# A change to a kernel

A Trainium2 kernel in Tile for eight cores. Each change is traced through the code before it is run; then its result is given, and at the end why.

## The inputs

From the reference program:

~~~python
D_MODEL = 1024
BATCH = 1
SEQ = 512
DEPTH = 2
GRID_W = 64
CTX_LEN = 256
N_MIXERS = 3
EPS = 1e-6
POOL_WINDOWS = (2, 4, 8, 16)
POOL_GROUPS = 4
POOL_GW = D_MODEL // POOL_GROUPS
HEAD_DIM = 128
N_HEADS = D_MODEL // HEAD_DIM
N_KV_HEADS = N_HEADS // 2
QKV_WIDTH = (N_HEADS + 2 * N_KV_HEADS) * HEAD_DIM
ROPE_BASE = 10000.0
Q_BLOCK = 128
CHUNK = 128
GMLP_HALF = 2 * D_MODEL
GMLP_GROUPS = 8
GMLP_GW = GMLP_HALF // GMLP_GROUPS
D_FF = 4 * D_MODEL
kernel_name = "hybrid_pool_gqa_gmlp_dit_block"
_drawn_inputs = setup_float32
def setup_float32(seed: int = 0) -> dict:
    key = jax.random.key(0)
    ks = jax.random.split(key, 24)
    f32 = jnp.float32
    D = D_MODEL
    nP, nA, nG = n_layers_of(0), n_layers_of(1), n_layers_of(2)
    def nrm(k, shape, s):
        return jax.random.normal(k, shape, f32) * s
    return {
        "x": nrm(ks[0], (BATCH, SEQ, D), 1.0),
        "c": nrm(ks[1], (BATCH, D), 1.0),
        "ctx": nrm(ks[2], (BATCH, CTX_LEN, D), 1.0),
        "c_ctx": nrm(ks[3], (D,), 1.0),
        "ada_w": nrm(ks[4], (DEPTH, D, 6 * D), 0.5 * D ** -0.5),
        "ada_b": nrm(ks[5], (DEPTH, 6 * D), 0.02),
        "norm_g": 1.0 + nrm(ks[6], (DEPTH, 2, D), 0.02),
        "mlp_w1": nrm(ks[7], (DEPTH, D, D_FF), D ** -0.5),
        "mlp_w2": nrm(ks[8], (DEPTH, D_FF, D), D_FF ** -0.5),
        "pool_w": nrm(ks[9], (nP, POOL_GROUPS, POOL_GW, POOL_GW), POOL_GW ** -0.5),
        "pool_scale": 1.0 + nrm(ks[10], (nP, D), 0.02),
        "attn_w_qkv": nrm(ks[11], (nA, D, QKV_WIDTH), D ** -0.5),
        "attn_w_o": nrm(ks[12], (nA, N_HEADS * HEAD_DIM, D), (N_HEADS * HEAD_DIM) ** -0.5),
        "attn_q_g": 1.0 + nrm(ks[13], (nA, HEAD_DIM), 0.02),
        "attn_k_g": 1.0 + nrm(ks[14], (nA, HEAD_DIM), 0.02),
        "gm_w_in": nrm(ks[15], (nG, D, 2 * GMLP_HALF), D ** -0.5),
        "gm_ln_g": 1.0 + nrm(ks[16], (nG, GMLP_HALF), 0.02),
        "gm_ln_b": nrm(ks[17], (nG, GMLP_HALF), 0.02),
        "gm_ws": nrm(ks[18], (nG, GMLP_GROUPS, CHUNK, CHUNK), CHUNK ** -0.5),
        "gm_bs": nrm(ks[19], (nG, GMLP_GROUPS, CHUNK), 0.02),
        "gm_w_out": nrm(ks[20], (nG, GMLP_HALF, D), GMLP_HALF ** -0.5),
        "final_g": 1.0 + nrm(ks[21], (D,), 0.02),
    }
def setup_float32(seed=0):
    import zlib
    import numpy as np
    out = dict(_drawn_inputs(seed))
    spreads = {}
    factors = {'ctx': 5.938,
     'norm_g': 4.136,
     'pool_scale': 8.0,
     'attn_q_g': 26.809,
     'attn_k_g': 28.134,
     'final_g': 7.471}
    for name, (base, spread) in spreads.items():
        noise = np.random.default_rng([zlib.crc32(name.encode()), seed]).standard_normal(out[name].shape)
        drawn = base * np.exp(spread * noise) if base else spread * noise
        out[name] = __import__('jax').numpy.asarray(drawn.astype(out[name].dtype))
    for name, factor in factors.items():
        out[name] = (out[name] * factor).astype(out[name].dtype)
    return out
def setup_inputs():
    return {k: jnp.asarray(v).astype(jnp.bfloat16) for k, v in setup_float32(0).items()}
~~~

## The kernel

This version passes the check below. Parts that the changes do not touch are left out, as marked.

~~~python
import numpy as np
import concourse.bass as bass
from concourse import mybir
from concourse.expressions import smax, smin
from concourse.masks import make_identity
F32 = mybir.dt.float32
BF16 = mybir.dt.bfloat16
F16 = mybir.dt.float16
ALU = mybir.AluOpType
# ... lines 10 to 16 stand in the diff
    return {
        "ada_w": (None, None, X),
        "ada_b": (None, X),
        "mlp_w1": (None, None, X),
        "mlp_w2": (None, X, None),
        "attn_w_o": (None, X, None),
    }
def pool_table():
    tab = np.zeros((8, 128, 5, 96), np.float32)
    for core in range(8):
        for length, own, halo, row0, col0 in ((512, 64, 80, 0, 0), (256, 32, 48, 80, 64)):
            start = min(max(own * core - 8, 0), length - halo)
            for i in range(own):
                pos = own * core + i
                for g, win in enumerate(WINDOWS):
                    lo, hi = max(pos - win // 2, 0), min(pos + win - win // 2, length)
# ... lines 33 to 48 left out
def kernel(tc, ins, outs):
# ... lines 50 to 59 left out
    ):
        VAR = (0, 0, 1)
        def psum(name):
            return pp.tile([128, 512], F32, name=name, tag="one")
        def psum2(name):
            return pp2.tile([128, 2, 512], F32, name=name, tag="two")
        def kt(ps, n):
            return ps[:, 0 : 8 * n].rearrange("p (k t) -> p k t", k=8)
        def const(shape, dt, name, tag=None):
            return cp.tile(shape, dt, name=name, **({"tag": tag} if tag else {}))
# ... lines 70 to 84 stand in the diff
        wo = const([128, 1024], BF16, "wo")
        rtab = const([128, 1152], F16, "rtab")
        poolw = const([128, 4, 2, 256], BF16, "poolw")
        idb = const([128, 128], BF16, "idb")
        idh = const([128, 128], F16, "idh")
# ... lines 90 to 95 stand in the diff
        xt = const([128, 1024], BF16, "xt")
        ptab = const([128, 5, 96], F16, "ptab")
        def rsqrt_eps(dst, src):
            nc.scalar.activation(dst, src, ACT.Ln, bias=epst[:])
            nc.scalar.activation(dst, dst, ACT.Exp, scale=-0.5)
        with (
            tc.collective(replica_groups=[list(range(8))], shared_outs=shared, sems=SEMS) as cc,
            tc.manual_schedule(),
        ):
            sems = list(cc.sems)
            def bcast(dst, src, **kw):
                sem = sems.pop(0)
                inc = cc.remote_dma_broadcast_einops(dst, src, remote_sem=sem, **kw)
                return lambda full: cc.wait_inc(sem, inc, acquire=[full])
            def gather(dst, src):
                bcast(dst[:].rearrange("p r k t -> p r (k t)"), src[:].rearrange("p k t -> p (k t)"),
                      repeat="R p f -> S p R f")(dst[:])
            def scatter(dst, src):
                bcast(dst[:], src[:].rearrange("p s d t -> p s (d t)"), rearrange="R p S f -> S p R f")(dst[:])
            def gate(t):
                nc.gpsimd.memset(t, 0.0)
            vecsrc = lambda ap: ap.rearrange("(a b) -> a b", b=128)
            adasrc = [ins["ada_w"][l, :, :].rearrange("(k p) n -> p k n", p=128) for l in range(2)]
            nc.scalar.dma_start(out=S1[0:8, :], in_=vecsrc(ins["c"][0, :]))
            nc.scalar.dma_start(out=S1[8:16, :], in_=vecsrc(ins["c_ctx"][:]))
            nc.scalar.preload_act_table_set("natural_log_exp_and_others")
            for kk in range(3):
# ... lines 123 to 132 stand in the diff
            nc.gpsimd.dma_start(out=xt[0:80, :], in_=ins["x"][0, bass.ds(s_lat, 80), :])
            nc.gpsimd.dma_start(out=xt[80:128, :], in_=ins["ctx"][0, bass.ds(s_ctx, 48), :])
            nc.gpsimd.dma_start(out=adaw[0][:, 6:8, :], in_=adasrc[0][:, 6:8, :])
            nc.gpsimd.dma_start(out=ptab[:].rearrange("p a b -> p (a b)"), in_=ptab_d[bass.ds(pid * 128, 128), :])
            nc.gpsimd.dma_start(out=poolw[:], in_=ins["pool_w"][0, :, :, :].rearrange("g (k p) d -> p g k d", p=128))
            pc = pp.tile([128, 16], BF16, name="pc", tag="one")
# ... lines 139 to 162 left out
            def ada_out(l, ps):
# ... lines 164 to 168 left out
                nc.vector.tensor_tensor(
                    md[:], tmp[:], vec[:, 6 * l : 6 * l + 6].unsqueeze(2).broadcast_to((128, 6, 2)), ALU.add
                )
                bcast(
                    mods[l][:].rearrange("p (r j) v -> p r (j v)", r=8), md[:].rearrange("p j v -> p (j v)"),
                    repeat="R p f -> S p R f",
# ... lines 175 to 181 stand in the diff
            rsqrt_eps(rx[:], ssx[:])
            vec = const([128, 52], F32, "vec")
# ... lines 184 to 186 left out
            qg, kg, fg = vec3[:, 0:1], vec3[:, 1:2], vec3[:, 2:10]
            pv = pp.tile([128, 52], BF16, name="pv", tag="one")
            nc.tensor.transpose(pv[:], S2[:], idb[0:52, 0:52])
            nc.vector.tensor_copy(vec[:], pv[:])
            ada_mm(0, pa0, (3,))
# ... lines 192 to 198 stand in the diff
                nc.tensor.matmul(
                    pxT[:, k // 4, 96 * (k % 4) : 96 * (k % 4) + 96],
                    xt[:, 128 * k : 128 * k + 128], ptab[:, 4, :], start=True, stop=True,
                )
            xT = const([128, 8, 96], F32, "xT")
# ... lines 204 to 213 left out
            def warm(n, w=512):
                ps = psum("warm")
                for _ in range(n):
                    nc.tensor.matmul(ps[:, 0:w], idb[:], xn[:, 0:w], start=True, stop=True)
            warm(3, 256)
            def chunk(l, q):
                return mods[l][:, 8 * q : 8 * q + 8, :]
# ... lines 221 to 226 left out
            def ch(sc, var, n):
                return sc[:, :, var : var + 1].broadcast_to((128, 8, n))
            def vmul(dst, a, b):
                nc.vector.tensor_tensor(dst, a, b, ALU.mult)
# ... lines 231 to 265 stand in the diff
            ppv = ppT[:, :, 0:384].rearrange("p a (b t) -> p a b t", t=96)
            pT = [None] * 4
            py = [None] * 4
            PART = ((0, 16, 0), (16, 32, 0), (32, 64, 0), (64, 96, 1))
            def pool_scale(s):
                lo, hi, var = PART[s]
# ... lines 272 to 290 left out
            vmul(Gp[:], chunk(0, 2), psc.unsqueeze(2).broadcast_to((128, 8, 2)))
            A1 = gscale(0, 1, 4, "A1")
# ... lines 293 to 299 stand in the diff
            c0[0].residual(py[0])
            c0[0].stat()
            warm(2)
            pool_scale(2)
            c0[1].residual(py[1])
            c0[0].finish()
# ... lines 306 to 329 left out
            wqkv = const([128, 8, 3, 128], BF16, "wqkv", "aw0")
# ... lines 331 to 361 left out
            def mlp0(s, hooks):
# ... lines 363 to 369 left out
                for f in range(4 if s else 0):
                    ps = psum("pz")
                    pvw = ps[:, 0:256].rearrange("p (r t) -> p r t", r=8)
# ... lines 373 to 381 left out
                part = rp.tile([128, 8, 8, 32], BF16, name="part", tag="part")
                for dt in range(8):
                    ps = psum("po")
                    for f in range(4):
                        nc.tensor.matmul(
# ... lines 387 to 401 stand in the diff
                ada_mm(1, pa1v, (0, 1, 2, 3))
                ada_out(1, pa1v)
            def ada1_scales():
# ... lines 405 to 412 stand in the diff
                    nc.vector.tensor_scalar(fdiag[:, k, :], idb[:], fg[:, k : k + 1], None, ALU.mult)
            def rope_consts():
                pg = pp.tile([128, 10], BF16, name="pg", tag="one")
                nc.tensor.transpose(pg[:], S3[:], idb[0:10, 0:10])
                nc.vector.tensor_copy(vec3[:], pg[:])
                for i, g in enumerate((qg, kg)):
# ... lines 419 to 438 left out
            mlp0(2, {
                ("f", 2): rope_consts,
                ("f", 3): lambda: c1[1].residual(reduce_pe(rcv[1], "01", 32)),
                ("d", 2): lambda: c1[1].stat(),
                ("d", 3): lambda: c1[1].finish(),
                ("d", 4): lambda: fdiags(0, 4),
                ("d", 5): lambda: fdiags(4, 8),
# ... lines 446 to 471 stand in the diff
                vmul(xh[:], ps[:, 0:256], rs[:])
                return xh
            def rope_mm(i, s, xh):
                pr = psum("pr")
                nc.tensor.matmul(pr[:, 0:256], rotm[i][:], xh[:], start=True, stop=True)
                t1 = rp.tile([128, 256], F32, name="t1", tag="t1")
                nc.gpsimd.tensor_mul(t1[:], xh[:], cosm[i][:, 256 * s : 256 * s + 256])
                return pr, t1
            def rope_add(i, s, prt, dst):
                pr, t1 = prt
                t2 = rp.tile([128, 256], F32, name="t2", tag="t2")
                vmul(t2[:], pr[:, 0:256], rtab[:, 512 + 256 * s : 768 + 256 * s])
                three = lambda t: t.rearrange("p (r u t) -> p r u t", r=8, u=2)
                if i:
                    vadd(dst, t1[:], t2[:])
                else:
# ... lines 488 to 496 stand in the diff
                for i in range(2):
                    nc.tensor.transpose(pt[:, i, :], vT[:, 128 * i : 128 * i + 128], idb[:])
                nc.scalar.activation(V[:, 2 * s : 2 * s + 2, :], pt[:], ACT.Copy)
# ... lines 500 to 541 stand in the diff
                        sc[:, lo:hi], qT[t // 2][:, 128 * (t % 2) : 128 * (t % 2) + 128], kT[:, lo:hi],
                        start=True, stop=True,
                    )
            def sctile():
                return psum2("sc")[:].rearrange("p a b -> p (a b)")
# ... lines 547 to 564 stand in the diff
            def negmax(t):
                nm = rp.tile([128, 1], F32, name="nm", tag="nm")
                rowmax(nm[:], sc[t][:, 0:768])
                return nm[:]
# ... lines 569 to 578 stand in the diff
                nc.vector.reciprocal(rsm[:], sm[:])
# ... lines 580 to 593 stand in the diff
                    if half and not act:
                        nc.vector.tensor_copy(dst, pt[:, 0:384])
                    else:
                        nc.scalar.activation(dst, pt[:, 0:384], ACT.Copy)
                return pTs
            def attend(t, pTs):
                po = psum("poT")
                for kk in range(6):
                    nc.tensor.matmul(po[:, 0:128], V[:, kk], pTs[:, kk], start=kk == 0, stop=kk == 5)
# ... lines 603 to 615 stand in the diff
                    ps = psum("pw")
                    for i in range(4):
                        dt = 4 * half + i
                        nc.tensor.matmul(
# ... lines 620 to 642 stand in the diff
            def phase2(t, z, hooks=((), ())):
                if t < 3:
                    part = rp.tile([128, 8, 8, 16], BF16, name="parto", tag="parto")
                for half in range(2):
                    ps = psum("po1")
                    for i in range(4):
# ... lines 649 to 663 stand in the diff
                    for fn in hooks[half]:
                        fn()
            class Last:
                def __init__(self, t):
                    self.t = t
                def reduce(self):
                    self.red = reduce_pe(rcv1[self.t], f"1{self.t}", 16)
                def half_red(self, h):
                    self.red = psum2("red13")[:, 0, 0:64]
                    for r in range(8):
                        nc.tensor.matmul(self.red, idb[:], rcv1[3 + h][:, r, :], start=r == 0, stop=r == 7)
# ... lines 675 to 686 stand in the diff
                        self.potw, self.ssp = [psum(f"potw{i}") for i in range(2)], psum2("ssf")[:, 0, :]
                    q = 32 * h
# ... lines 689 to 700 left out
                def wide_finish(self):
                    t = self.t
                    rs = rp.tile([64, 1], F32, name="rsg", tag="rsg")
# ... lines 704 to 708 left out
                    dst = out[0, :, :].rearrange("(r s p) f -> s p r f", s=4, p=16)[t]
                    for q, eng in ((0, nc.sync), (32, nc.scalar if t == 3 else nc.sync)):
                        part = finv[t][:, :, 16 * q : 16 * q + 512]
                        bcast(part, ot[q : q + 16], repeat="R p f -> S p R f")(part)
                        eng.dma_start(out=dst[:, :, 16 * q : 16 * q + 512], in_=part)
                def turn(self, i):
                    self.pot.append(psum(f"pot{i}"))
                    for k in range(4):
                        nc.tensor.matmul(
                            self.pot[i][0:16, 128 * k : 128 * k + 128],
# ... lines 719 to 732 stand in the diff
                    self.pot = []
                    self.turn(0)
                    for k in range(8):
                        nc.tensor.matmul(ps[:, 0:1], self.sq[:, k, :], ones[:, 0:1], start=k == 0, stop=k == 7)
                    self.turn(1)
                    rs = rp.tile([16, 1], F32, name="rsf", tag="rsf")
                    nc.scalar.activation(rs[:], ps[:, 0:1], ACT.Ln, bias=epst[0:16])
                    nc.scalar.activation(rs[:], rs[:], ACT.Exp, scale=-0.5)
                    self.rs = rs
                def store(self):
# ... lines 743 to 746 left out
                    dst = out[0, :, :].rearrange("(r s p) f -> s p r f", s=4, p=16)[t]
                    bcast(finv[t], ot, repeat="R p f -> S p R f")(finv[t])
                    nc.sync.dma_start(out=dst, in_=finv[t])
# ... lines 750 to 752 left out
                    nc.gpsimd.memset(t[:], 0.0)
# ... lines 754 to 819 stand in the diff
            last[2].reduce()
            last[2].residual()
            last[3].half_red(0)
            last[3].half_residual(0)
# ... lines 824 to 833 left out
~~~

## The check

Each version is built for the chip and then run in the instruction-level simulator with its race detector on. The run must end, and the outputs must be finite and agree with the reference within bounds. A version can fail by a data race, a semaphore race, a deadlock, NaN or inf, wrong values, a read of memory that it has not written, or a refusal by the build. The simulator fills memory that was never written with NaN and refuses most reads of bytes that still belong to an earlier tile. Tile gives a tile its slot at its first write; tiles of one tag take their slots in the order in which the code first writes them, while other ready work may be reordered; a deadlock over slots is found when the kernel is built. The race detector takes semaphore waits and drains, with what follows from them, as order. Queue order serves between TensorE's matmuls and transposes, except in the row-tile case below; on another engine it does not order a compute instruction's write after an earlier compute instruction's read, whatever the distance. It also counts as data races, when nothing orders them, two engines on one PSUM bank and 32-partition quadrant, reads included; two matmuls from different row tiles of one tiling mode into one bank and quadrant; and two Pool instructions in which different Q7 cores both read or both write the same 16 partitions, the cores being counted from each operand's start partition. A wait on an engine's compute instruction covers its earlier compute instructions. Most reads of SBUF or PSUM bytes last written under another tensor's name are refused, padding included.

## Change 1, to the kernel above

~~~diff
--- before.py
+++ after.py
@@ -10,7 +10,7 @@
 ACT = mybir.ActivationFunctionType
 AX = mybir.AxisListType
 EPS = 1e-6
-SEMS = 31
+SEMS = 36
 WINDOWS = (2, 4, 8, 16)
 def input_shard_spec():
     X = ("core_a", "core_b", "hbm")
@@ -70,15 +70,17 @@
         mods = [const([128, 48, 2], F32, f"mods{l}") for l in range(2)]
         m_all = [const([128, 8, 8, 16], F16, f"m0_all{s}") for s in range(2)]
         m_all += [const([128, 8, 8, 32], F16, f"m0_all{s}") for s in (2, 3)]
-        m1_all = [const([128, 8, 8, 16], F16, f"m1_all{t}") for t in range(4)]
-        a_all = [const([128, 8, 8, 32], F16, f"a_all{s}") for s in range(3)]
+        m1_all = [const([128, 8, 8, 16], BF16, f"m1_all{t}") for t in range(4)]
+        a_all = [const([128, 8, 8, 32], F16 if s < 2 else BF16, f"a_all{s}") for s in range(3)]
+        sta = const([128, 8, 64], F32, "sta")
+        st1 = [const([128, 8, 40], F32, f"st1{t}") for t in range(4)]
         rcv = [const([128, 8, 256], BF16, f"rcv{s}") for s in range(3)]
         rcvo = [const([128, 8, 128], BF16, f"rcvo{t}") for t in range(4)]
         rcv1 = [const([128, 8, 128], BF16, f"rcv1{t}") for t in range(3)]
         rcv1 += [const([128, 8, 64], BF16, f"rcv13{h}") for h in range(2)]
         fin = const([112, 8, 1024], BF16, "fin")
         finv = [fin[32 * t : 32 * t + 16] for t in range(4)]
-        shared = [t[:] for t in (*mods, *m_all, *m1_all, *a_all, *rcv, *rcvo, *rcv1)] + finv
+        shared = [t[:] for t in (*mods, *m_all, *m1_all, *a_all, sta, *st1, *rcv, *rcvo, *rcv1)] + finv
         adaw = [const([128, 8, 768], BF16, f"adaw{l}", f"aw{l}") for l in range(2)]
         w1 = [const([128, 8, 512], BF16, "w1_0", "wa")]
         w2 = [const([128, 4, 1024], BF16, "w2_0", "wb")]
@@ -90,6 +92,9 @@
         ones = const([128, 128], BF16, "ones")
         ones_h = const([128, 128], BF16, "ones_h")
         epst = const([128, 1], F32, "epst")
+        lneps = const([128, 1], F32, "lneps")
+        idf = const([128, 128], F32, "idf")
+        one_row = const([1, 128], BF16, "one_row")
         S1 = const([16, 128], BF16, "S1")
         S2 = const([52, 128], BF16, "S2")
         S3 = const([10, 128], BF16, "S3")
@@ -123,10 +128,13 @@
                 nc.sync.dma_start(out=adaw[0][:, 2 * kk : 2 * kk + 2, :], in_=adasrc[0][:, 2 * kk : 2 * kk + 2, :])
             nc.scalar.dma_start(out=S2[0:12, :], in_=ins["ada_b"][:, :].rearrange("l (a b) -> (l a) b", b=128))
             nc.vector.memset(epst[:], EPS)
+            nc.vector.memset(lneps[:], float(np.log(EPS)))
             nc.vector.memset(ones[:], 1.0 / 1024)
             nc.vector.memset(ones_h[:], 1.0 / 128)
+            nc.vector.memset(one_row[:], 1.0)
             make_identity(nc, idb[:])
             nc.vector.tensor_copy(idh[:], idb[:])
+            nc.vector.tensor_copy(idf[:], idb[:])
             pid = nc.gpsimd.partition_id()
             s_lat = smin(smax(pid * 64 - 8, 0), 432)
             s_ctx = smin(smax(pid * 32 - 8, 0), 208)
@@ -175,7 +183,7 @@
                 )(mods[l][:])
             pa0 = psum("pa0")
             ada_mm(0, pa0, (0, 1, 2))
-            scr = wp.tile([128, 1024], BF16, name="scr")
+            scr = wp.tile([128, 1024], BF16, name="scr", tag="scr")
             ssx = wp.tile([128, 1], F32, name="ssx")
             nc.scalar.activation(scr[:], xt[:], ACT.Square, scale=1.0 / 32, accum_out=ssx[:])
             rx = wp.tile([128, 1], F32, name="rx")
@@ -192,7 +200,7 @@
             ada_out(0, pa0)
             gate(w1[0][0:1, 0, 0:1])
             nc.sync.dma_start(out=w1[0][:], in_=ins["mlp_w1"][0, :, :].rearrange("(k p) n -> p k n", p=128))
-            xn = wp.tile([128, 1024], F16, name="xn")
+            xn = wp.tile([128, 1024], F16, name="xn", tag="scr")
             nc.vector.tensor_scalar(xn[:], xt[:], rx[:], None, ALU.mult)
             pxT = psum2("pxT")
             for k in range(8):
@@ -231,35 +239,67 @@
             def vadd(dst, a, b):
                 nc.vector.tensor_tensor(dst, a, b, ALU.add)
             class Chain:
-                def __init__(self, n, var, name, G, h_prev, A, B, dst, h=None):
+                def __init__(self, n, var, name, h_prev, A, dst, G=None, B=None, h=None, st=None, pe=False):
                     self.n, self.var, self.name, self.G, self.h_prev = n, var, name, G, h_prev
-                    self.A, self.B, self.dst = A, B, dst
+                    self.A, self.B, self.dst, self.st, self.pe = A, B, dst, st, pe
                     self.h = h if h is not None else const([128, 8, n], F32, f"h{name}")[:]
                 def residual(self, ps):
                     n = self.n
-                    vmul(self.h, kt(ps, n), ch(self.G, self.var, n))
-                    vadd(self.h, self.h, self.h_prev)
+                    src = self.h
+                    if self.pe:
+                        src = kt(ps, n)
+                    elif self.G is not None:
+                        vmul(self.h, kt(ps, n), ch(self.G, self.var, n))
+                        vadd(self.h, self.h, self.h_prev)
+                    else:
+                        vadd(self.h, kt(ps, n), self.h_prev)
                     self.sq = rp.tile([128, 8, n], BF16, name="sq", tag=f"sq{n}")
-                    nc.scalar.activation(self.sq[:], self.h, ACT.Square)
-                    self.u = rp.tile([128, 8, n], F32, name="u", tag=f"u{n}")
-                    vmul(self.u[:], self.h, ch(self.A, self.var, n))
+                    if self.st is not None:
+                        u = rp.tile([128, 8, n], BF16, name="m", tag=f"m{n}")
+                        vmul(u[:], src, ch(self.A, self.var, n))
+                        gather(self.dst, u)
+                        nc.scalar.activation(self.sq[:], src, ACT.Square)
+                    else:
+                        nc.scalar.activation(self.sq[:], src, ACT.Square)
+                        self.u = rp.tile([128, 8, n], F32, name="u", tag=f"u{n}")
+                        vmul(self.u[:], src, ch(self.A, self.var, n))
+                    if self.pe and self.var == 0:
+                        nc.scalar.activation(self.h, src, ACT.Copy)
                 def stat(self):
                     n = self.n
                     ps = psum(f"ss{self.name}")
                     for k in range(8):
                         nc.tensor.matmul(ps[:, 0:n], ones[:], self.sq[:, k, :], start=k == 0, stop=k == 7)
                     self.rs = rp.tile([128, n], F32, name="rs", tag=f"rs{n}")
-                    rsqrt_eps(self.rs[:], ps[:, 0:n])
+                    if self.st is None:
+                        return rsqrt_eps(self.rs[:], ps[:, 0:n])
+                    st = rp.tile([128, self.st.shape[2]], F32, name="st", tag=f"st{n}")
+                    nc.scalar.activation(self.rs[:], ps[:, 0:n], ACT.Ln, bias=epst[:])
+                    if self.var:
+                        nc.scalar.activation(st[:, 0:n], self.rs[:], ACT.Exp, scale=-0.5)
+                        nc.scalar.activation(st[:, n : 3 * n // 2].bitcast(BF16), self.rs[:], ACT.Exp, scale=0.5)
+                        nc.scalar.activation(st[:, 3 * n // 2 : 2 * n].bitcast(BF16), self.rs[:], ACT.Exp, bias=lneps[:])
+                    else:
+                        nc.scalar.activation(st[:, 2 * n : 5 * n // 2].bitcast(BF16), self.rs[:], ACT.Exp, scale=0.5)
+                        nc.scalar.activation(
+                            st[:, 0 : 2 * n].rearrange("p (a t) -> p a t", a=2),
+                            self.rs[:].unsqueeze(1).broadcast_to((128, 2, n)), ACT.Exp, scale=-0.5,
+                        )
+                    bcast(self.st[:], st[:], repeat="R p f -> S p R f")(self.st[:])
                 def finish(self):
                     n = self.n
                     m = rp.tile([128, 8, n], F16, name="m", tag=f"m{n}")
                     vmul(self.u[:], self.u[:], self.rs[:].unsqueeze(1).broadcast_to((128, 8, n)))
                     vadd(m[:], self.u[:], ch(self.B, self.var, n))
                     gather(self.dst, m)
-            def reduce_pe(buf, name, n):
+            def reduce_pe(buf, name, n, prev=None):
                 ps = psum(f"red{name}")
+                if prev is not None:
+                    nc.tensor.matmul(kt(ps, n), idf[:], prev, start=True, stop=False)
                 for r in range(8):
-                    nc.tensor.matmul(ps[:, 0 : 8 * n], idb[:], buf[:, r, :], start=r == 0, stop=r == 7)
+                    nc.tensor.matmul(
+                        ps[:, 0 : 8 * n], idb[:], buf[:, r, :], start=r == 0 and prev is None, stop=r == 7
+                    )
                 return ps
             A0 = gscale(0, 0, 1, "A0")
             Gp = const([128, 8, 2], F32, "Gp")
@@ -293,7 +333,7 @@
             h1 = [const([128, 8, 32], F32, f"h0{s}") for s in range(3)]
             h1p = [h1[0][:, :, 0:16], h1[0][:, :, 16:32], h1[1][:], h1[2][:]]
             c0 = [
-                Chain(hi - lo, var, f"0{s}", Gp, xT[:, :, lo:hi], A1, chunk(0, 3), m_all[s], h1p[s])
+                Chain(hi - lo, var, f"0{s}", xT[:, :, lo:hi], A1, m_all[s], G=Gp, B=chunk(0, 3), h=h1p[s])
                 for s, (lo, hi, var) in enumerate(PART)
             ]
             warm(3, 256)
@@ -387,15 +427,15 @@
                             ps[:, 0:256], w2[0][:, f, 128 * dt : 128 * dt + 128], z[:, f],
                             start=f == 0, stop=f == 3,
                         )
-                    copy_to(part[:, :, dt, :], ps, dt)
+                    copy_to(part[:, :, dt, :], ps, dt, chunk(0, 5)[:, dt, VAR[s] : VAR[s] + 1])
                     hooks.get(("d", dt), lambda: None)()
                 scatter(rcv[s], part)
-            def copy_to(dst, ps, i):
+            def copy_to(dst, ps, i, g):
                 src = ps[:, 0:256].rearrange("p (r t) -> p r t", r=8)
                 if i % 2:
-                    nc.vector.tensor_copy(dst, src)
+                    nc.vector.tensor_scalar(dst, src, g, None, ALU.mult)
                 else:
-                    nc.scalar.activation(dst, src, ACT.Copy)
+                    nc.scalar.activation(dst, src, ACT.Copy, scale=g)
             c1 = [None] * 3
             AB = {}
             def ada1_tail():
@@ -405,8 +445,14 @@
                 AB[2] = gscale(1, 0, 1, "A2")
                 AB[3] = gscale(1, 1, 4, "A3")
                 for s in range(3):
-                    c1[s] = Chain(32, VAR[s], f"1{s}", chunk(0, 5), h1[s][:], AB[2], chunk(1, 0), a_all[s])
+                    late = {"st": sta, "pe": True} if s == 2 else {"B": chunk(1, 0)}
+                    c1[s] = Chain(32, VAR[s], f"1{s}", h1[s][:], AB[2], a_all[s], **late)
+                nc.vector.tensor_copy(cB[:, 0], chunk(1, 0)[:, :, 1])
+                nc.vector.tensor_copy(cB[:, 1], chunk(1, 3)[:, :, 0])
             rotm, cosm = [], []
+            cB = const([128, 2, 8], BF16, "cB")
+            crow = const([1, 2, 128], BF16, "crow")
+            crow1 = const([1, 512], BF16, "crow1")
             fdiag = const([128, 8, 128], BF16, "fdiag")
             def fdiags(lo, hi):
                 for k in range(lo, hi):
@@ -446,26 +492,55 @@
             })
             w1.append(const([128, 8, 512], BF16, "w1_1", "wa"))
             w2.append(const([128, 4, 1024], BF16, "w2_1", "wb"))
-            gate(w1[1][0:1, 0, 0:1])
-            nc.sync.dma_start(out=w1[1][:], in_=ins["mlp_w1"][1, :, :].rearrange("(k p) n -> p k n", p=128))
+            def load_w1():
+                gate(w1[1][0:1, 0, 0:1])
+                nc.sync.dma_start(out=w1[1][:], in_=ins["mlp_w1"][1, :, :].rearrange("(k p) n -> p k n", p=128))
+            def load_w2():
+                gate(w2[1][0:1, 0, 0:1])
+                nc.sync.dma_start(out=w2[1][:], in_=ins["mlp_w2"][1, :, :].rearrange("(k p) n -> p k n", p=128))
             qT = [const([128, 256], F16, f"qT{s}") for s in range(2)]
             kT = const([128, 768], F16, "kT")
             V = const([128, 6, 128], BF16, "V")
             def project(ps, s, c):
+                pvw = ps[:, 0:256].rearrange("p (r t) -> p r t", r=8)
                 for k in range(8):
                     nc.tensor.matmul(
-                        ps[:, 0:256].rearrange("p (r t) -> p r t", r=8), wqkv[:, k, c, :], a_all[s][:, :, k, :],
-                        start=k == 0, stop=k == 7,
+                        pvw, wqkv[:, k, c, :], a_all[s][:, :, k, :], start=k == 0, stop=k == 7 and s < 2,
                     )
+                if s == 2:
+                    nc.tensor.matmul(pvw, crow[0:1, c - 1, :], sta[0:1, :, 32:48].bitcast(BF16), start=False, stop=True)
+            def shift_rows():
+                pcol = psum("pcol")
+                for j in range(2):
+                    for k in range(8):
+                        nc.tensor.matmul(
+                            pcol[:, j : j + 1], wqkv[:, k, j + 1, :], cB[:, 0, k : k + 1], start=k == 0, stop=k == 7,
+                        )
+                ccol = wp.tile([128, 2], BF16, name="ccol")
+                nc.vector.tensor_copy(ccol[:], pcol[:, 0:2])
+                return ccol
+            def shift_turn(ccol):
+                prow = pp.tile([1, 2, 128], BF16, name="prow", tag="one")
+                for j in range(2):
+                    nc.tensor.transpose(prow[:, j, :], ccol[:, j : j + 1], idb[:])
+                nc.vector.tensor_copy(crow[:], prow[:])
             def square(ps):
                 sq = rp.tile([128, 256], BF16, name="hsq", tag="hsq")
                 nc.scalar.activation(sq[:], ps[:, 0:256], ACT.Square)
                 return sq
-            def head_stat(sq):
+            def head_stat(sq, s=0):
                 ss = psum("hs")
-                nc.tensor.matmul(ss[:, 0:256], ones_h[:], sq[:], start=True, stop=True)
+                nc.tensor.matmul(ss[:, 0:256], ones_h[:], sq[:], start=True, stop=s < 2)
                 rs = rp.tile([128, 256], F32, name="hrs", tag="hrs")
-                rsqrt_eps(rs[:], ss[:, 0:256])
+                if s < 2:
+                    rsqrt_eps(rs[:], ss[:, 0:256])
+                    return rs
+                nc.tensor.matmul(
+                    ss[:, 0:256].rearrange("p (r t) -> p r t", r=8), one_row[:], sta[0:1, :, 48:64].bitcast(BF16),
+                    start=False, stop=True,
+                )
+                nc.scalar.activation(rs[:], ss[:, 0:256], ACT.Ln)
+                nc.scalar.activation(rs[:], rs[:], ACT.Exp, scale=-0.5)
                 return rs
             def normed(ps, rs):
                 xh = rp.tile([128, 256], F16, name="xh", tag="xh")
@@ -488,9 +563,13 @@
                     vadd(dst.rearrange("p (u r t) -> p r u t", r=8, u=2), three(t1[:]), three(t2[:]))
             def rope(i, s, xh, dst):
                 rope_add(i, s, rope_mm(i, s, xh), dst)
-            def v_copy(ps):
+            def v_copy(s, ps):
                 vT = rp.tile([128, 256], BF16, name="vT", tag="vT")
-                nc.scalar.activation(vT[:], ps[:, 0:256], ACT.Copy)
+                if s == 2:
+                    three = lambda t: t.rearrange("p (r t) -> p r t", r=8)
+                    vmul(three(vT[:]), three(ps[:, 0:256]), sta[:, :, 0:32])
+                else:
+                    nc.scalar.activation(vT[:], ps[:, 0:256], ACT.Copy)
                 return vT
             def v_trans(s, vT):
                 pt = pp.tile([128, 2, 128], BF16, name="ptv", tag="one")
@@ -500,42 +579,10 @@
             pj = [psum2(f"pj{s}") for s in range(2)]
             pk = [pj[s][:, 0, :] for s in range(2)]
             pq = [pj[s][:, 1, :] for s in range(2)]
-            pvs = [None] * 3
             def project_v(s):
-                pvs[s] = psum(f"pvs{s}")
-                project(pvs[s], s, 2)
-                return v_copy(pvs[s])
-            kd = lambda s: kT[:, 256 * s : 256 * s + 256]
-            project(pk[0], 0, 1)
-            project(pq[0], 0, 0)
-            sqk = square(pk[0])
-            sqq = square(pq[0])
-            vT0 = project_v(0)
-            rk = head_stat(sqk)
-            xk = normed(pk[0], rk)
-            rq = head_stat(sqq)
-            c1[2].residual(reduce_pe(rcv[2], "02", 32))
-            project(pk[1], 1, 1)
-            krot = rope_mm(1, 0, xk)
-            v_trans(0, vT0)
-            c1[2].stat()
-            rope_add(1, 0, krot, kd(0))
-            xq0 = normed(pq[0], rq)
-            project(pq[1], 1, 0)
-            c1[2].finish()
-            gate(w2[1][0:1, 0, 0:1])
-            nc.sync.dma_start(out=w2[1][:], in_=ins["mlp_w2"][1, :, :].rearrange("(k p) n -> p k n", p=128))
-            sqk = square(pk[1])
-            sqq = square(pq[1])
-            vT1 = project_v(1)
-            rk = head_stat(sqk)
-            xk = normed(pk[1], rk)
-            qrot = rope_mm(0, 0, xq0)
-            rq = head_stat(sqq)
-            rope_add(0, 0, qrot, qT[0][:])
-            rope(1, 1, xk, kd(1))
-            xq = normed(pq[1], rq)
-            v_trans(1, vT1)
+                ps = psum(f"pvs{s}")
+                project(ps, s, 2)
+                return v_copy(s, ps)
             def scores(t, sc, parts):
                 for lo, hi in parts:
                     nc.tensor.matmul(
@@ -547,18 +594,44 @@
             def rowmax(dst, src):
                 nc.vector.tensor_reduce(dst, src, AX.X, ALU.max, negate=True)
             sc = [None] * 4
+            kd = lambda s: kT[:, 256 * s : 256 * s + 256]
+            project(pk[0], 0, 1)
+            ccol = shift_rows()
+            project(pq[0], 0, 0)
+            sqk = square(pk[0])
+            shift_turn(ccol)
+            rk0 = head_stat(sqk)
+            sqq = square(pq[0])
+            rq0 = head_stat(sqq)
+            c1[2].residual(reduce_pe(rcv[2], "02", 32, h1[2][:]))
+            load_w1()
+            project(pk[1], 1, 1)
+            c1[2].stat()
+            xk0 = normed(pk[0], rk0)
+            krot0 = rope_mm(1, 0, xk0)
+            xq0 = normed(pq[0], rq0)
+            qrot0 = rope_mm(0, 0, xq0)
+            sqk = square(pk[1])
+            rope_add(1, 0, krot0, kd(0))
+            vT0 = project_v(0)
+            rk1 = head_stat(sqk)
+            rope_add(0, 0, qrot0, qT[0][:])
+            xk1 = normed(pk[1], rk1)
+            krot1 = rope_mm(1, 1, xk1)
+            load_w2()
             pkc = psum("pkc")
             project(pkc, 2, 1)
             sqk = square(pkc)
-            for t in range(2):
-                sc[t] = sctile()
-                scores(t, sc[t], ((0, 512),))
+            rope_add(1, 1, krot1, kd(1))
+            v_trans(0, vT0)
             nm2c = rp.tile([128, 2], F32, name="nm2c", tag="nm2c")
+            sc[0] = sctile()
+            scores(0, sc[0], ((0, 512),))
+            rkc = head_stat(sqk, 2)
             rowmax(nm2c[:, 0:1], sc[0][:, 0:512])
-            rk = head_stat(sqk)
-            nc.vector.scalar_tensor_tensor(kd(2), pkc[:, 0:256], kg, rk[:], ALU.mult, ALU.mult)
-            vT2 = project_v(2)
-            v_trans(2, vT2)
+            nc.vector.scalar_tensor_tensor(kd(2), pkc[:, 0:256], kg, rkc[:], ALU.mult, ALU.mult)
+            sc[1] = sctile()
+            scores(1, sc[1], ((0, 512),))
             def late_max(t, parts):
                 scores(t, sc[t], parts)
                 return negmax(t)
@@ -569,10 +642,11 @@
             def late_scores(t):
                 sc[t] = sctile()
                 scores(t, sc[t], ((0, 512), (512, 768)))
+            att = const([128, 8, 768], F16, "att", "aw1")
             def exps(t, nm):
-                p = rp.tile([128, 768], F16, name="p")
+                p = att[:, t, :]
                 sm = rp.tile([128, 1], F32, name="sm")
-                nc.scalar.activation(p[:], sc[t][:, 0:768], ACT.Exp, bias=nm, accum_out=sm[:])
+                nc.scalar.activation(p, sc[t][:, 0:768], ACT.Exp, bias=nm, accum_out=sm[:])
                 return p, sm
             def diag(sm):
                 rsm = rp.tile([128, 1], F32, name="rsm")
@@ -580,14 +654,14 @@
                 D = rp.tile([128, 128], F16, name="D")
                 nc.vector.tensor_scalar(D[:], idh[:], rsm[:], None, ALU.mult)
                 return D
-            def trans(p, D, act=False):
-                pTs = rp.tile([128, 6, 128], BF16, name="pTs")
+            def trans(t, act=False):
+                (p, _), pTs = P[t], att[:, 4 + t, :].rearrange("p (a b) -> p a b", a=6)
                 for half in range(2):
                     pt = psum("ptr")
                     for i in range(3):
                         kk = 3 * half + i
                         nc.tensor.matmul(
-                            pt[:, 128 * i : 128 * i + 128], p[:, 128 * kk : 128 * kk + 128], D[:],
+                            pt[:, 128 * i : 128 * i + 128], p[:, 128 * kk : 128 * kk + 128], D[t][:],
                             start=True, stop=True,
                         )
                     dst = pTs[:, 3 * half : 3 * half + 3].rearrange("p a b -> p (a b)")
@@ -603,13 +677,16 @@
                 oT = rp.tile([128, 128], BF16, name="oT", tag="oT")
                 nc.scalar.activation(oT[:], po[:, 0:128], ACT.Copy)
                 return oT
-            def copy_half(dst, ps, eng):
+            def copy_half(dst, ps, eng, g):
                 n = dst.shape[2]
                 src = ps.rearrange("p (d r t) -> p r d t", d=n, r=8)
                 if eng:
-                    nc.vector.tensor_copy(dst, src)
+                    vmul(dst, src, g.unsqueeze(1).broadcast_to((128, 8, n, 16)))
                 else:
-                    nc.scalar.activation(dst, src, ACT.Copy)
+                    for d in range(n):
+                        nc.scalar.activation(dst[:, :, d, :], src[:, :, d, :], ACT.Copy, scale=g[:, d, :])
+            def gate_of(q, lo, hi):
+                return chunk(1, q)[:, lo:hi, 0:1]
             def out_proj(t, oT):
                 part = rp.tile([128, 8, 8, 16], BF16, name="parto", tag="parto")
                 for half in range(2):
@@ -620,23 +697,28 @@
                             ps[:, 128 * i : 128 * i + 128], wo[:, 128 * dt : 128 * dt + 128], oT[:],
                             start=True, stop=True,
                         )
-                    copy_half(part[:, :, 4 * half : 4 * half + 4, :], ps[:], half)
+                    copy_half(part[:, :, 4 * half : 4 * half + 4, :], ps[:], half, gate_of(2, 4 * half, 4 * half + 4))
                 scatter(rcvo[t], part)
             def phase1(t, hooks):
-                z = rp.tile([128, 4, 128], BF16, name="z1", tag="z1")
+                z = rp.tile([128, 2, 8, 2, 16], BF16, name="z1", tag="z1")
                 for g in range(2):
                     ps = psum("pz1")
                     for i in range(2):
                         f = 2 * g + i
-                        pvw = ps[:, 128 * i : 128 * i + 128].rearrange("p (r t) -> p r t", r=8)
+                        pvw = ps[:, 0:256].rearrange("p (r f t) -> p r f t", r=8, f=2)[:, :, i, :]
                         for k in range(8):
                             nc.tensor.matmul(
                                 pvw, w1[1][:, k, 128 * f : 128 * f + 128], m1_all[t][:, :, k, :],
-                                start=k == 0, stop=k == 7,
+                                start=k == 0, stop=False,
                             )
+                        nc.tensor.matmul(
+                            pvw, crow1[0:1, 128 * f : 128 * f + 128], st1[t][0:1, :, 32:40].bitcast(BF16), start=False, stop=True
+                        )
                     r = rp.tile([128, 256], F32, name="relu", tag="t2")
-                    nc.scalar.activation(r[:], ps[:, 0:256], ACT.Relu)
-                    vmul(z[:, 2 * g : 2 * g + 2].rearrange("p a b -> p (a b)"), r[:], r[:])
+                    rows = lambda v: v.rearrange("p (r t) -> p r t", r=8)
+                    rs = st1[t][:, :, 0:32]
+                    nc.vector.scalar_tensor_tensor(rows(r[:]), rows(ps[:, 0:256]), 0.0, rs, ALU.max, ALU.mult)
+                    nc.scalar.activation(z[:, g].rearrange("p r f t -> p (r f t)"), r[:], ACT.Square)
                     for fn in hooks[g]:
                         fn()
                 return z
@@ -649,15 +731,18 @@
                         dt = 4 * half + i
                         for f in range(4):
                             nc.tensor.matmul(
-                                ps[:, 128 * i : 128 * i + 128], w2[1][:, f, 128 * dt : 128 * dt + 128], z[:, f],
+                                ps[:, 128 * i : 128 * i + 128].rearrange("p (r t) -> p r t", r=8),
+                                w2[1][:, f, 128 * dt : 128 * dt + 128], z[:, f // 2, :, f % 2, :],
                                 start=f == 0, stop=f == 3,
                             )
                     if t < 3:
-                        copy_half(part[:, :, 4 * half : 4 * half + 4, :], ps[:], half)
+                        copy_half(
+                            part[:, :, 4 * half : 4 * half + 4, :], ps[:], half, gate_of(5, 4 * half, 4 * half + 4)
+                        )
                     else:
                         ph = rp.tile([128, 8, 4, 16], BF16, name="parth", tag="parth")
-                        copy_half(ph[:, :, 0:2, :], ps[:, 0:256], 0)
-                        copy_half(ph[:, :, 2:4, :], ps[:, 256:512], 1)
+                        copy_half(ph[:, :, 0:2, :], ps[:, 0:256], 0, gate_of(5, 4 * half, 4 * half + 2))
+                        copy_half(ph[:, :, 2:4, :], ps[:, 256:512], 1, gate_of(5, 4 * half + 2, 4 * half + 4))
                         scatter(rcv1[3 + half], ph)
                     if t < 3 and half:
                         scatter(rcv1[t], part)
@@ -675,12 +760,7 @@
                 def half_residual(self, h):
                     self.h, self.sq = hs3[self.t - 2]
                     sl = slice(4 * h, 4 * h + 4)
-                    hf = rp.tile([128, 4, 16], F32, name="h4h", tag="h4h")
-                    vmul(
-                        hf[:], self.red.rearrange("p (k t) -> p k t", k=4),
-                        chunk(1, 5)[:, sl, 0:1].broadcast_to((128, 4, 16)),
-                    )
-                    vadd(self.h[:, sl, 0:16], hf[:], c2[3].h[:, sl, :])
+                    vadd(self.h[:, sl, 0:16], self.red.rearrange("p (k t) -> p k t", k=4), c2[3].h[:, sl, :])
                     nc.scalar.activation(self.sq[:, sl, 0:16], self.h[:, sl, 0:16], ACT.Square)
                 def wide_turn(self, h):
                     if h == 0:
@@ -719,14 +799,12 @@
                             self.h[:, 4 * i + k, :], fdiag[:, 4 * i + k, :], start=True, stop=True,
                         )
                 def residual(self):
-                    hf = rp.tile([128, 8, 16], F32, name="h4", tag="h4")
-                    vmul(hf[:], kt(self.red, 16), ch(chunk(1, 5), 0, 16))
                     if self.t == 2:
                         self.h, self.sq = hs3[0]
                     else:
                         self.h = rp.tile([128, 8, 16], BF16, name="h4b", tag="h4b")
                         self.sq = rp.tile([128, 8, 16], BF16, name="sq", tag="sq16")
-                    vadd(self.h[:, :, 0:16], hf[:], c2[self.t].h)
+                    vadd(self.h[:, :, 0:16], kt(self.red, 16), c2[self.t].h)
                     nc.scalar.activation(self.sq[:, :, 0:16], self.h[:, :, 0:16], ACT.Square)
                 def stat(self):
                     ps = psum2("ssf")[0:16, 0, :]
@@ -754,66 +832,82 @@
             ots = const([48, 1024], BF16, "ots")
             c2 = [
                 Chain(
-                    16, 0, f"2{t}", chunk(1, 2), c1[t // 2].h[:, :, 16 * (t % 2) : 16 * (t % 2) + 16],
-                    AB[3], chunk(1, 3), m1_all[t],
+                    16, 0, f"2{t}", c1[t // 2].h[:, :, 16 * (t % 2) : 16 * (t % 2) + 16],
+                    AB[3], m1_all[t], st=st1[t], pe=t == 0,
                 )
                 for t in range(4)
             ]
             last = [Last(t) for t in range(4)]
-            red = lambda t: c2[t].residual(reduce_pe(rcvo[t], f"o{t}", 16))
-            p = [None] * 4
+            red = lambda t: c2[t].residual(reduce_pe(rcvo[t], f"o{t}", 16, c2[t].h_prev if t == 0 else None))
+            def project_q1():
+                pq1 = psum("pq1")
+                project(pq1, 1, 0)
+                return pq1
+            def shift_row1():
+                ps = psum("prow1")
+                for k in range(8):
+                    nc.tensor.matmul(ps[0:1, :], cB[:, 1, k : k + 1], w1[1][:, k, :], start=k == 0, stop=k == 7)
+                nc.vector.tensor_copy(crow1[:], ps[0:1, :])
+            P = [None] * 4
             D = [None] * 4
             scores(0, sc[0], ((512, 768),))
             rowmax(nm2c[:, 1:2], sc[0][:, 512:768])
             nm0t = rp.tile([128, 1], F32, name="nm", tag="nm")
             nc.vector.tensor_tensor(nm0t[:], nm2c[:, 0:1], nm2c[:, 1:2], ALU.min)
             nm0 = nm0t[:]
-            nm1 = late_max(1, ((512, 768),))
+            scores(1, sc[1], ((512, 768),))
+            vT1 = project_v(1)
+            P[0] = exps(0, nm0)
+            nm1 = negmax(1)
+            vT2 = project_v(2)
+            v_trans(1, vT1)
+            D[0] = diag(P[0][1])
+            P[1] = exps(1, nm1)
+            pt0 = trans(0)
+            v_trans(2, vT2)
+            D[1] = diag(P[1][1])
+            pq1 = project_q1()
+            o0 = attend(0, pt0)
+            sqq = square(pq1)
+            pt1 = trans(1)
+            out_proj(0, o0)
+            rq1 = head_stat(sqq)
+            xq = normed(pq1, rq1)
             prt = rope_mm(0, 1, xq)
-            warm(8)
-            p[0] = exps(0, nm0)
-            D[0] = diag(p[0][1])
-            p[1] = exps(1, nm1)
-            D[1] = diag(p[1][1])
-            pt0 = trans(p[0][0], D[0])
+            o1 = attend(1, pt1)
             rope_add(0, 1, prt, qT[1][:])
-            o0 = attend(0, pt0)
-            pt1 = trans(p[1][0], D[1])
-            out_proj(0, o0)
+            out_proj(1, o1)
+            shift_row1()
+            red(0)
             late_scores(2)
+            c2[0].stat()
             nm2 = negmax(2)
-            o1 = attend(1, pt1)
-            out_proj(1, o1)
             late_scores(3)
-            p[2] = exps(2, nm2)
-            red(0)
-            warm(5, 256)
-            D[2] = diag(p[2][1])
-            c2[0].stat()
-            c2[0].finish()
-            pt2 = trans(p[2][0], D[2], act=True)
+            P[2] = exps(2, nm2)
             red(1)
-            o2 = attend(2, pt2)
-            nm3 = negmax(3)
-            p[3] = exps(3, nm3)
-            D[3] = diag(p[3][1])
+            D[2] = diag(P[2][1])
+            c2[1].stat()
             late = {}
             def tile2():
+                late["p2"] = trans(2, act=True)
+            def tile2b():
+                o2 = attend(2, late["p2"])
                 out_proj(2, o2)
-                c2[1].stat()
-                c2[1].finish()
+                nm3 = negmax(3)
+                P[3] = exps(3, nm3)
+                D[3] = diag(P[3][1])
             def tile3():
-                late["p3"] = trans(p[3][0], D[3])
-            z0 = phase1(0, ([tile2], [tile3]))
+                late["p3"] = trans(3)
+            z0 = phase1(0, ([tile2], [tile2b]))
             def tile3b():
                 o3 = attend(3, late["p3"])
-                red(2)
                 out_proj(3, o3)
-            phase2(0, z0, ([tile3b], [c2[2].stat, c2[2].finish]))
-            z1 = phase1(1, ([], []))
+            z1 = phase1(1, ([tile3], [tile3b]))
+            red(2)
+            phase2(0, z0, ([], [c2[2].stat]))
+            z2 = phase1(2, ([], []))
             red(3)
-            z2 = phase1(2, ([c2[3].stat, c2[3].finish], [last[0].reduce, last[0].residual]))
-            phase2(1, z1, ([], [last[0].stat, last[0].store]))
+            phase2(1, z1, ([last[0].reduce, last[0].residual], [c2[3].stat, last[0].stat, last[0].store]))
             z3 = phase1(3, ([], []))
             phase2(2, z2, ([last[1].reduce, last[1].residual], [last[1].stat, last[1].store]))
             phase2(3, z3)
~~~

### Trace

1. Hunks in order.
- `SEMS` 31→36.
- `m1_all` and `a_all[2]` become BF16; new shared `sta` [128,8,64] and four `st1` [128,8,40] F32.
- New constants `lneps`, `idf`, `one_row`; `scr` and `xn` share a tag.
- `Chain` is reordered with `st`/`pe`; `reduce_pe` gains `prev`.
- `copy_to` and `copy_half` take a gate; `cB`, `crow`, `crow1` are added.
- `project`, `head_stat`, `v_copy` gain a context form; `shift_rows`, `shift_turn`, `shift_row1` are new.
- `p`/`pTs` become slices of `att` (tag `aw1`); `phase1`/`phase2` change the layout of `z`.
- `Last` loses its gate multiply, and the final schedule is reordered.

2. Do 36 semaphores suffice? `bcast` pops one each. Before: mods 2, m 4, a 3, m1 4, rcv 3, rcvo 4, rcv1 3+2, two `store`, two `wide_finish` of two each: 25+2+4=31. The change adds `stat` broadcasts for `c1[2]` and `c2[0..3]`, five. Each `st` chain still gathers once, in `residual` instead of `finish`, and none of the five calls `finish` any more. 36 matches.

3. Is every byte of `st` written? For `var` 1, n=32: 0:32 float, 32:48 as 32 BF16, 48:64 as 32 BF16; width 64. For `var` 0, n=16: 0:32 as two copies through `a=2`, 32:40 as 16 BF16; width 40. Both full. The broadcast `R p f -> S p R f` fills [128,8,64] or [128,8,40]. `shared` lists all five receivers, and no tag is named for them, so a remote write meets no earlier local owner there.

4. Is the algebra right? The gathered value is hA without rs or shift. With `crow` = WᵀB and st[32:48] = exp(0.5 ln) = 1/rs, the PSUM holds (true projection)/rs. V multiplies by `sta[:, :, 0:32]` = rs: right. For k the true norm is ps·(ms' + eps/rs²)^-½, and st[48:64] = exp(ln(ms+eps)+ln eps) = eps/rs². `one_row` carries weight 1 against `ones_h` 1/128 on the squares. The `Ln` has no bias, so eps enters once. Index: `j+1` = 1, 2 and `crow[0:1, c - 1, :]` with c = 1, 2 agree; B is `chunk(1, 0)[:, :, 1]`, the context variant. It closes.

5. `phase1`: `crow1` is built from `cB[:, 1]` = `chunk(1, 3)` variant 0, multiplied by 1/rs of 16 tokens per rank. max(ps,0)·rs equals relu of the true value as rs>0, then Square. Layout: ps columns (r f t) = 8·2·16 = 256; `rs` view [128,8,32] repeats 16 tokens for f=0,1. z is written `z[:, g]` as (r f t) and read `z[:, f // 2, :, f % 2, :]`: f=0→(0,0), f=3→(1,1). Right.

6. PSUM bits. In `phase1` group i=1 starts after group i=0 has ended, so the cleared bits cost nothing (the Trainium skill's PSUM page: `first_mm` clears bits, not data). The same holds for the two columns of `pcol`. In `project` s=2, the K=1 matmul has `start=False`, after k=7 with `stop` false. In `reduce_pe` with `prev`, the fp32 identity starts and r=0 has `start=r == 0 and prev is None`, false. Accumulates.

7. Does the K=1 matmul form a row-tile conflict with the K=128 ones? Its operands start at partition 0: `crow[0:1]`, `sta[0:1]`, `one_row`, `crow1[0:1]`, `st1[t][0:1]`. It would be the row tile at 0; no second row tile of that mode writes the bank, and the full-array matmul is not of the same mode. The rule names different row tiles of one mode, and row group 0 is used by both. No conflict shown.

8. Operands. `idf` and `h1[2]` are both F32. `vmul`, `vadd` and `scalar_tensor_tensor` each take one PSUM input. `copy_half` has `g` [128,n,1]→[128,1,n,1]→(128,8,n,16): three free dims. ACT scales are `g[:, d, :]`, [128,1]. The transposes write BF16 `prow` from BF16 `ccol`, 128 contiguous elements each, an even count. gpsimd receives no PSUM operand. BF16 DMAs go from BF16 `u` to BF16 destinations, so there is no cast.

9. Gates moved before the scatter: chunk(0,5) with `VAR[s]`, chunk(1,2) in `out_proj`, chunk(1,5) in `phase2`; for t=3 the halves take lo..lo+2 and lo+2..lo+4. Gate times a sum equals the sum of gated parts. `c1` and `c2` pass no `G`, and `Last` adds directly. `h` of `c1[2]` is never written; are there readers? `c2` reads `c1[t // 2]`, 0 and 1 only. `c2[0]` has `pe` and variant 0, so its `h` is written by the Copy; `last[0]` reads it later.

10. `att` on `aw1`: `adaw[1]` is last read by `ada_mm(1, ...)`, before the attention. Size 8·768·2 = 12288 B, equal to `adaw`. Reads: P[t] slice after `exps(t)`; slice 4+t after both halves of `trans(t)`. Any other `aw1` user would stand in left-out lines. `xn` follows `scr`, whose only printed access is the ACT Square before it.

11. PSUM slots. Two-bank tiles from pj0 on: pj0, pj1, sc0, sc1, sc2, sc3, then `ssf` and `red13`. sc0 needs pj0 read: `xq0` is earlier. sc1 needs pj1 read: `xk1` is earlier, and `pq[1]` is no longer used. sc2 needs `exps(0)`, sc3 `exps(1)`, the first `ssf` `exps(2)`, the next `exps(3)` in `tile2b`. All are earlier.

12. One-bank tiles with two pj tiles present: at most four. krot0 and qrot0 are held together with pvs0 and hs: four at most, and pvs0 is read at once. `pq1` is held across poT, two ptr, two pw and hs; would strict rotation of four block the first pw? Slots come from a free pool; poT and ptr are read before, so one or more are free. No cycle.

13. SBUF pool rotation: t1 two live (krot0, qrot0), hrs two, hsq two, vT two (vT1, vT2), z1 two (z0, z1, then z1, z2). sq16: c2[3] and last[0] overlap; even with one slot, TensorE reaches `c2[3].stat` without waiting for last[0]'s Square.

14. Order of data: `shift_row1` follows `load_w1`; kd(0), kd(1) and qT[0] precede `scores`; kd(2) precedes 512:768; qT[1] precedes `late_scores(2)`. V blocks 0, 1, 2 precede `attend(0)`. `c2[t].stat` precedes `phase1(t)` for t=0..3. `cB` is assigned before the `mlp0` calls that run its writer. SBUF: about 9.6 KB of new constants against `scr`, `p`, `pTs`, `h4`, `h4h` removed; the total cannot be formed.

15. Precision: hA now in BF16 instead of F16, 1/rs in BF16; errors near 0.4% per element average over 1024 terms. Not a bound breach on its face.

16. Weighing: no fault followed to a failure. The riskiest new access is the K=1 accumulate reading `sta[0:1, :, 32:48]`, closed by the broadcast wait `(self.st[:])` in `stat` and the full write of `st`. Remaining doubt lies in the slots and space of left-out lines. The forecast is a pass.

Verdict before the run: it passes the check (chance of passing: 77 in 100).

### Result

The version passed the check.

## Why change 1 passed

A near version produced NaN or inf:

~~~text
concourse.bass_interp.WorkerFailure: Worker process crashed during simulation: 5 (exit code 1), 6 (exit code 1)
Worker 5 raised bass_rust.NonfiniteError: st_1091 has 128 nan elements, 0.78125%
(The other workers' errors are in this exception's `raised`, and on stderr.)
~~~

From that version to this one (the hunks that bear on the fault; 5 others are left out):

~~~diff
--- before.py
+++ after.py
@@ -274,14 +274,14 @@
                     if self.st is None:
                         return rsqrt_eps(self.rs[:], ps[:, 0:n])
-                    st = rp.tile([128, self.st.shape[2]], BF16, name="st", tag=f"st{n}")
+                    st = rp.tile([128, self.st.shape[2]], F32, name="st", tag=f"st{n}")
                     nc.scalar.activation(self.rs[:], ps[:, 0:n], ACT.Ln, bias=epst[:])
                     if self.var:
-                        nc.scalar.activation(st[:, 0 : 2 * n].bitcast(F32), self.rs[:], ACT.Exp, scale=-0.5)
-                        nc.scalar.activation(st[:, 2 * n : 3 * n], self.rs[:], ACT.Exp, scale=0.5)
-                        nc.scalar.activation(st[:, 3 * n : 4 * n], self.rs[:], ACT.Exp, bias=lneps[:])
+                        nc.scalar.activation(st[:, 0:n], self.rs[:], ACT.Exp, scale=-0.5)
+                        nc.scalar.activation(st[:, n : 3 * n // 2].bitcast(BF16), self.rs[:], ACT.Exp, scale=0.5)
+                        nc.scalar.activation(st[:, 3 * n // 2 : 2 * n].bitcast(BF16), self.rs[:], ACT.Exp, bias=lneps[:])
                     else:
-                        nc.scalar.activation(st[:, 4 * n : 5 * n], self.rs[:], ACT.Exp, scale=0.5)
+                        nc.scalar.activation(st[:, 2 * n : 5 * n // 2].bitcast(BF16), self.rs[:], ACT.Exp, scale=0.5)
                         nc.scalar.activation(
-                            st[:, 0 : 4 * n].bitcast(F32).rearrange("p (a t) -> p a t", a=2),
+                            st[:, 0 : 2 * n].rearrange("p (a t) -> p a t", a=2),
                             self.rs[:].unsqueeze(1).broadcast_to((128, 2, n)), ACT.Exp, scale=-0.5,
                         )
~~~

The near version broke at the packed `st` row, which carries fp32 rs beside BF16 copies of other statistics. The near version declared it BF16 and wrote rs through `st[:, 0 : 2 * n].bitcast(F32)`. Each fp32 word then also counts as two BF16 elements, and its low half is only mantissa bits. When those bits fall on an all-ones exponent with a nonzero fraction, the element reads as NaN although rs is finite.

The message fits: 128 elements at 0.78125% means 16384 in all, which is the [128, 128] BF16 `st` of the context chain. That averages one element per partition, which fits, because `ones[:]` gives every partition the same sum. The message names no instruction, but its count is that of the whole tile in BF16 (read as F32 it would have 8192 elements), so the finiteness test judged it through a BF16 view, which is what the broadcast's source `st[:]` is, since it takes no bitcast.

Now `st = rp.tile([128, self.st.shape[2]], F32, ...)` keeps rs whole. The BF16 values go through `.bitcast(BF16)`, two per word. Such a word takes its fp32 exponent from one finite BF16, so it cannot be NaN or inf. The receivers `sta` and `st1` are F32 too, and readers bitcast exactly the columns written as BF16. The rule comes from the message and the code.

On a chip. No chip run of this version is shown, and a pass in the simulator leaves that open.

The trace in hindsight. The forecast was right, but no step asked what the packed words look like in the dtype of the view through which the broadcast reads them. Step 3 came nearest: its widths 64 and 40 and full coverage hold, yet coverage alone would also have cleared the version that gave NaN. Step 4's column check holds.

Step 13 is false at "hsq two": each `head_stat(...)` on a `square` result stands before the next `square`, so one is live at a time. In step 12, `rope_add(1, 0, krot0, kd(0))` stands before `project_v(0)`, so in code order krot0 is read out before pvs0 is written; but the read is VectorE's and the write TensorE's, so the two can still be held together, as that step counts them. Step 15's averaging over 1024 terms covers hA but not 1/rs, which enters through a single K=1 product.

Steps 11 and 12 rested on pool sizes in left-out lines, and step 12 also on a free-pool rule that the printed code does not show; step 10 on left-out uses of `aw1`; step 2's 31 on calls in left-out lines, those of `wide_finish` among them (the two `store` calls are printed). The pass settles slots, space, semaphore count and the precision doubt of step 15 for the simulator.

To carry over. When fp32 and BF16 values share one broadcast tile, check that every element is finite in the dtype of each view through which it is read: BF16 pairs read through an F32 view stay finite, while fp32 halves read through a BF16 view may not.
